# A change to a kernel

A Trainium2 kernel in raw Bass. Each change is traced through the code before it is run; then its result is given, and at the end why.

## The inputs

From the reference program:

~~~python
D_MODEL = 1024
BATCH = 1
SEQ = 256
DEPTH = 2
MLA_HEADS = 8
MLA_NOPE = 64
MLA_ROPE = 32
MLA_QK = MLA_NOPE + MLA_ROPE
MLA_V = 64
MLA_Q_RANK = 384
MLA_KV_RANK = 256
ROPE_BASE = 10000.0
Q_BLOCK = 128
GLA_HEADS = 4
GLA_DK = 64
GLA_DV = 128
GLA_GATE_RANK = 16
GLA_TAU = 16.0
GLA_CHUNK = 64
S5_CH = 512
S5_GROUP = 16
S5_GROUPS = S5_CH // S5_GROUP
S5_STATE = 64
S5_DT_MIN = 0.001
S5_DT_MAX = 0.1
N_BRANCH = 3
BRANCH_W = 512
D_FF = 4 * D_MODEL
EPS = 1e-6
IN_SIZES = (MLA_Q_RANK, MLA_KV_RANK, MLA_ROPE,
            GLA_HEADS * GLA_DK, GLA_HEADS * GLA_DK, GLA_HEADS * GLA_DV, GLA_GATE_RANK, GLA_HEADS * GLA_DV,
            S5_CH,
            N_BRANCH * D_MODEL)
D_IN = sum(IN_SIZES)
DEPTH_2 = 1
HEAD_DIM = 64
HEADS_PER_GROUP = 8
DILATED_GROUPS = ((128, 1), (512, 4), (2048, 16))
N_GROUPS = len(DILATED_GROUPS)
N_ATTN_HEADS = N_GROUPS * HEADS_PER_GROUP
ATTN_W = N_ATTN_HEADS * HEAD_DIM
ATTN_OUT_W = HEADS_PER_GROUP * HEAD_DIM
BLOCK = 128
RMS_EPS = 1e-6
def setup_inputs(seed=0):
    out = dict(first_inputs(seed))
    for name, value in second_inputs(seed + 1).items():
        if name != "x":
            out[name + "_2"] = value
    return out
def setup_inputs(seed=0):
    import zlib
    import numpy as np
    out = dict(_drawn_inputs(seed))
    spreads = {}
    factors = {'mla_q_norm_g': 8.0,
     'mla_kv_norm_g': 8.0,
     'mla_q_head_g': 8.0,
     'mla_k_head_g': 8.0,
     'gla_b_gate': 2.752,
     'gla_out_g': 5.876,
     's5_lam_re': 64.0,
     's5_b_re': 3.423,
     's5_b_im': 3.375,
     's5_c_re': 3.444,
     's5_c_im': 3.448,
     's5_b_glu': 48.772,
     'gate_b': 8.0,
     'rel_bias_table_2': 8.005,
     'b_glu_2': 18.075,
     'b_dw_2': 9.731,
     'b_conv_ln_2': 18.719,
     'b_conv_out_2': 12.407,
     'g_post_ffn_2': 8.524,
     'g_pre_mix_2': 6.216,
     'g_conv_ln_2': 6.663,
     'g_post_mix_2': 7.252}
    for name, (base, spread) in spreads.items():
        noise = np.random.default_rng([zlib.crc32(name.encode()), seed]).standard_normal(out[name].shape)
        drawn = base * np.exp(spread * noise) if base else spread * noise
        out[name] = __import__('jax').numpy.asarray(drawn.astype(out[name].dtype))
    for name, factor in factors.items():
        out[name] = (out[name] * factor).astype(out[name].dtype)
    return out
~~~

## The kernel

This version passes the check below. Parts that the changes do not touch are left out, as marked.

~~~python
import numpy as np
P = 128
T = 256
NT = T // P
DM = 1024
KD = DM // P
DEPTH = 2
HEADS, NOPE, ROPE, VD = 8, 64, 32, 64
QK = NOPE + ROPE
QR, KVR = 384, 256
GH, GDK, GDV, GRANK, CHUNK = 4, 64, 128, 16, 64
S5C, S5G, S5I, S5N = 512, 32, 16, 64
SJ = S5G * S5N // P
FF = 4 * DM
EPS = 1e-6
# ... lines 16 to 31 left out
RING = 3
ROWS = {}
def _rows():
    at = 0
# ... lines 36 to 39 left out
        ROWS[name] = (at, n)
        at += n
    return at
N_ROWS = _rows()
def shape_constants():
    f = np.float32
    parts, where, at = [], {}, 0
    def add(name, a):
        nonlocal at
        full = np.zeros((P, a.shape[1]), f)
        full[:a.shape[0]] = a
        parts.append(full)
        where[name] = (at, a.shape[1])
# ... lines 53 to 58 stand in the diff
    add("keep", np.broadcast_to((np.arange(T) % CHUNK != 0).astype(f), (P, T)).copy())
    pos = np.arange(T, dtype=f)
    inv = (f(10000.0) ** (-np.arange(0, ROPE, 2, dtype=f) / f(ROPE))).astype(f)
    ang = (inv[:, None] * pos[None, :]).astype(f)
    cs = np.zeros((P, T), f)
    sn = np.zeros((P, T), f)
# ... lines 65 to 68 left out
    r = np.zeros((P, ROPE), f)
# ... lines 70 to 72 left out
        r[NOPE + m, h + m] = 1.0
    add("rope_rot", r)
# ... lines 75 to 85 stand in the diff
    def __call__(self, l, k):
        return self.per * l + k + self.base
# ... lines 88 to 113 left out
def build(nc, A, consts_dram, oneh_dram, where, out_dram, scratch):
# ... lines 115 to 121 left out
    A = dict(A, w_in_z=A["w_in"])
# ... lines 123 to 133 left out
    U_Z, U_GV, U_GG, U_UQ, U_UKV, U_QS, U_KS, U_GLU, U_FF = 0, 10, 12, 13, 17, 23, 28, 43, 45
# ... lines 135 to 139 left out
    NU = U_FF + NCH
    PG_BANKS = 3
    PGF = 2
    ctx = ExitStack()
    with ctx:
        def sb(name, shape, dt=f32, c=ctx):
# ... lines 146 to 148 left out
        def sig(name, per, base=0):
            return Signal(sem(name), per, base)
        xt = sb("xt", [P, NT, DM])
# ... lines 152 to 159 left out
        sq = sb("sq", [P, KD, T])
        cst = sb("cst", [P, consts_dram.shape[1]])
# ... lines 162 to 169 left out
        fr = sb("fr", [P, 2, 2, T])
        rows = sb("rows", [P, P])
        cols = sb("cols", [P, P])
        def C(name, p0=0, p1=P):
            at, n = where[name]
# ... lines 175 to 181 left out
        G = sb("G", [P, 3 * KD, T], c=first)
        y_hi = sb("y_hi", [P, 4, T], f32r, c=branch_in)
        y_lo = sb("y_lo", [P, 4, T], f32r, c=branch_in)
# ... lines 185 to 195 left out
        Bn = fr[:, 0, :, :].rearrange("p a (j i) -> p a j i", j=SJ)
        Cn = fr[:, 1, :, :].rearrange("p a (q n) -> p a q n", q=4)
# ... lines 198 to 228 left out
        ps = ctx.enter_context(nc.psum_tensor("ps", [P, 8 * 512], f32))
# ... lines 230 to 239 left out
        def pair(i):
            return bank(i).rearrange("p (a t) -> p a t", a=2)
        PG = [bank(i) for i in range(PG_BANKS)]
# ... lines 243 to 246 left out
        NP = KD // 2
        def piece(x, p):
            return x[:, 2 * p:2 * p + 2, :]
        def tok(x, i):
            return x[:, i // 2, 512 * (i % 2):512 * (i % 2) + 512]
# ... lines 252 to 255 left out
        def ps_piece(p):
            return PAall[:, 2 * T * p:2 * T * p + 2 * T].rearrange("p (a t) -> p a t", t=T)
        def ps_half(k, b):
            at = 2048 * (k - 1) + DM * b
# ... lines 260 to 262 left out
        loaded = [sem(f"loaded{i}") for i in range(RING)]
        def load_sem(l, i):
            return loaded[(NS * l + i) % RING]
        def load_count(l, i):
            return 16 * ((NS * l + i) // RING + 1)
# ... lines 268 to 270 left out
        evac = sig("evac", NU, 1)
        act_step = sig("act_step", STEPS_ACT)
# ... lines 273 to 280 stand in the diff
        norm_ln = sig("norm_ln", 8)
        norm_rs = sig("norm_rs", 4)
        dg_ok = sig("dg_ok", 4)
        ht_ps = sig("ht_ps", 2 * NP)
        tm_out = sig("tm_out", 6)
        mh_ok = sig("mh_ok", NP)
        ml_ok = sig("ml_ok", NP)
        hf_ok = sig("hf_ok", 2 * NP)
        hh_ok = sig("hh_ok", 2 * NP)
        hl_ok = sig("hl_ok", 2 * NP)
# ... lines 291 to 297 stand in the diff
        qk_rs = sig("qk_rs", 2)
        qk_n = sig("qk_n", 2)
# ... lines 300 to 312 left out
        yh_ok = sig("yh_ok", 2)
        yl_ok = sig("yl_ok", 2)
        mg_ok = sig("mg_ok", 3 * NP)
# ... lines 316 to 344 left out
        y_rd = sig("y_rd", 4)
        ge_in = sig("ge_in", 1)
# ... lines 347 to 353 stand in the diff
            return I_FF if c == 0 else I_FF + 4 * c - 2
        def down_at(c):
            return I_FF + 4 * c + (4 if c < NCH - 1 else 2)
        def col(name, i=0, p0=0, p1=P):
            at = ROWS[name][0] + i
            return cols[p0:p1, at:at + 1]
# ... lines 360 to 393 left out
        vec2_in = sig("vec2_in", 0)
# ... lines 395 to 426 left out
        post_ok = sig("post_ok", 0)
# ... lines 428 to 432 left out
        def col2(name, i=0):
            at = ROWS2[name][0] + i
# ... lines 435 to 444 left out
        S_AT, PT_AT = 2048, 3072
        def o2_ps(pr):
            return reverse(PY[:, 0:T].rearrange("p (n c) -> p n c", c=P))
        def norm_rows(act, A_, l, k, b, ready):
            n = 2 * (2 * k + b)
            c = [nt[:, 2 * n + i:2 * n + i + 1] for i in range(4)]
            act.wait_ge(*ready(2 * b))
            A_(tok(sqt, 2 * b), tok(xt, 2 * b), ACT.Square, accum_out=c[0]).then_inc(norm_sq.s, 1)
            act.wait_ge(norm_sq.s, norm_sq(l, n + 1))
            A_(c[1], c[0], ACT.Identity, scale=1.0 / DM, bias=C("eps")).then_inc(norm_ln.s, 1)
            act.wait_ge(*ready(2 * b + 1))
            A_(tok(sqt, 2 * b + 1), tok(xt, 2 * b + 1), ACT.Square, accum_out=c[2]).then_inc(norm_sq.s, 1)
            act.wait_ge(norm_sq.s, norm_sq(l, n + 2))
            act.wait_ge(norm_ln.s, norm_ln(l, n + 1))
            A_(c[3], c[2], ACT.Ln, scale=1.0 / DM, bias=c[1]).then_inc(norm_ln.s, 1)
            act.wait_ge(norm_ln.s, norm_ln(l, n + 2))
            A_(c[3], c[3], ACT.Exp, scale=-0.5).then_inc(norm_rs.s, 1)
            act.wait_ge(norm_rs.s, norm_rs(l, 2 * k + b + 1))
            A_(diag[b], C("ident"), ACT.Copy, scale=c[3]).then_inc(dg_ok.s, 1)
# ... lines 464 to 470 left out
        def norm_lo(dve, stt, l, gain_col, gain, at=0):
            for j in range(KD):
                if j % 2 == 0:
                    dve.wait_ge(hh_ok.s, hh_ok(l, at + j // 2 + 1))
# ... lines 475 to 487 left out
        def merged_hi(act, A_, l, at, p):
            act.wait_ge(hf_ok.s, hf_ok(l, at + p + 1))
            A_(piece(h_hi, p), ps_piece(p), ACT.Copy).then_inc(mh_ok.s, 1)
        def merged(dve, tt, stt, l, first_slab, g, other, at, factor):
            for p in range(NP + 1):
                if p < NP:
                    dve.wait_ge(used.s, used(l, first_slab + p + 1))
                    stt(ps_piece(p), piece(g, p), 1.0, ps_piece(p), ALU.add, ALU.mult).then_inc(mg_ok.s, 1)
                    dve.wait_ge(mg_ok.s, mg_ok(l, at + p + 1))
                    stt(ps_piece(p), ps_piece(p), factor, piece(other, p), ALU.mult, ALU.add).then_inc(hf_ok.s, 1)
                if p:
                    dve.wait_ge(mh_ok.s, mh_ok(l, p))
                    tt(piece(h_lo, p - 1), ps_piece(p - 1), piece(h_hi, p - 1), ALU.subtract).then_inc(ml_ok.s, 1)
        def down(MM, l, w, f, k, first_k, last_k, blocks=(0, 1)):
            by_rows(MM, l, w, f_hi[f], f_lo[f], k, first_k, last_k, ps_tok, blocks)
        def by_rows(MM, l, w, f_h, f_l, k, first_k, last_k, out, blocks=(0, 1)):
# ... lines 504 to 512 left out
                              start=first_k and n == 0, stop=last_k and n == 2, skip_group_check=True)
                    if last_k and n == 2 and 2 * b + h < 3:
                        last.then_inc(tm_out.s, 1)
# ... lines 516 to 534 stand in the diff
                sp.dma_start(tabl[33 * g:33 * g + 32, :], oneh_dram[33 * g:33 * g + 32, 384:408]).then_inc(tab_z.s, 16)
            for g in range(3):
                sp.dma_start(tabl[33 * g + 32:33 * g + 33, :], oneh_dram[33 * g + 32:33 * g + 33, 384:408])\
                    .then_inc(tab_in.s, 16)
            sp.dma_start(wdw, A["w_dw_2"][0]).then_inc(tab_in.s, 16)
        def second_bias(sp):
            for g in range(3):
                sp.dma_start(tabl[33 * g:33 * g + 32, 8 * g:8 * g + 8],
                             A["rel_bias_table_2"][:, 8 * g:8 * g + 8]).then_inc(tab_in.s, 16)
# ... lines 544 to 547 left out
        def sp_second(sp):
            for i in range(N2):
# ... lines 550 to 557 left out
                src = A[w + "_2"][0, r0:r0 + kt * P, c0:c0 + n].rearrange("(k p) n -> p k n", p=P)
                sp.dma_start(slab2(i, raw), src).then_inc(load_sem(L, i), 16)
                if i == J_CO:
                    sp.wait_ge(conv_ok.s, 1)
                    for r, name in enumerate(("g_post_mix_2", "g_post_ffn_2")):
                        spread = bass.AP(A[name].tensor, 0, [[0, P], [1, DM]])
# ... lines 564 to 573 stand in the diff
                if not is_split2(SL2[i]):
                    continue
                pool.wait_ge(hi_done.s, hi_done(L, SPN2[i + 1]))
                pool.wait_ge(used.s, used(L, i - RING + 1))
                nc.gpsimd.tensor_tensor(out=w_lo[(NS * L + i) % RING][:, 0:kt * n], in0=raw[(NS * L + i) % RING][:, 0:kt * n],
                                        in1=w_hi[(NS * L + i) % RING][:, 0:kt * n], op=ALU.subtract).then_inc(lo_done.s, 1)
        def act_second(act):
# ... lines 581 to 583 left out
            def link(ins):
                step[0] += 1
                ins.then_inc(step2_a.s, 1)
                act.wait_ge(step2_a.s, step[0])
            def prep(upto):
                while ready[0] < min(upto, N2):
                    i = ready[0]
                    ready[0] += 1
                    if not is_split2(SL2[i]):
                        continue
                    _, _, kt, _, n = SL2[i]
                    act.wait_ge(load_sem(L, i), load_count(L, i))
                    act.wait_ge(used.s, used(L, i - RING + 1))
                    A_(w_hi[(NS * L + i) % RING][:, 0:kt * n], raw[(NS * L + i) % RING][:, 0:kt * n], ACT.Copy).then_inc(hi_done.s, 1)
            def evacuate(u, last, writes):
                prep(last + RING)
                act.wait_ge(used.s, used(L, last + 1))
                for n, (o, i, f, kw) in enumerate(writes):
                    ins = A_(o, i, f, **kw)
                    if n == len(writes) - 1:
                        ins.then_inc(evac.s, 1)
            def rms(src, n, dst, eps="eps"):
                act.preload_act_table_set("natural_log_exp_and_others")
                link(A_(dst, src, ACT.Ln, scale=1.0 / n, bias=C(eps)))
                return A_(dst, dst, ACT.Exp, scale=-0.5)
            def pre_norm(k):
                for b in range(NT):
# ... lines 611 to 619 stand in the diff
                    if j % 2:
                        ins.then_inc(hh_ok.s, 1)
            def post_norm(k, slab):
                act.preload_act_table_set("natural_log_exp_and_others")
                for b in range(NT):
# ... lines 625 to 645 left out
            for r, (V0, J0, dst) in enumerate(((V_Q, J_Q, q2), (V_K, J_K, k2))):
                for u in range(6):
                    src = PG[(V0 + u) % 3].rearrange("p (n c) -> p n c", c=P)
# ... lines 649 to 657 left out
            A_(rs[:, T:2 * T], PY[:, 0:T], ACT.Copy, scale=1.0 / DM).then_inc(mu_ok.s, 1)
            act.wait_ge(xc_ok.s, 1)
            A_(sq[:, :, :], CA[:, :, :], ACT.Square).then_inc(lsq_ok.s, 1)
# ... lines 661 to 666 left out
            def take_pair(pr):
                act.wait_ge(pv2_ps.s, pr + 1)
                A_(o2_hi[:, pr, :].rearrange("p (n c) -> p n c", c=P), o2_ps(pr), ACT.Copy).then_inc(o2_ok.s, 1)
# ... lines 670 to 672 left out
            for n in range(16):
# ... lines 674 to 677 left out
                A_(PT2[n % 2][:, 0:w], ps[:, PT_AT:PT_AT + w], ACT.Copy).then_inc(pt2_ok.s, 1)
# ... lines 679 to 726 left out
            def link(ins):
                step[0] += 1
                ins.then_inc(step2_d.s, 1)
                dve.wait_ge(step2_d.s, step[0])
            def tt(out, a, b, op):
                return V.tensor_tensor(out=out, in0=a, in1=b, op=op)
            def stt(out, a, s, b, op0, op1):
                return V.scalar_tensor_tensor(out=out, in0=a, scalar=s, in1=b, op0=op0, op1=op1)
# ... lines 735 to 841 left out
        def pe_second(pe):
            MM = nc.tensor.matmul
            ones = C("ones")
# ... lines 845 to 900 left out
            def scores(n):
# ... lines 902 to 906 left out
                for g in range(3):
                    t = (8 * g + h) // 2
                    at = S_AT + w * g
# ... lines 910 to 915 left out
            pe.wait_ge(evac.s, evac(L, V_V + 6))
            scores(0)
            pe.wait_ge(lsq_ok.s, 1)
            sums(sq, KD, PY[:, 0:T]).then_inc(ln_ps.s, 1)
# ... lines 920 to 953 left out
            pe.wait_ge(evac.s, evac(L, V_FF))
# ... lines 955 to 973 left out
        def y_take(dve, l, g, stt):
            dve.wait_ge(y_ps.s, y_ps(l, 2 * g + 2))
            stt(sq[:, g, :], Z[:, Z_SU + g, :], col("s5_d", g), PY[:, 0:T], ALU.mult, ALU.add)\
                .then_inc(y_rd.s, 1)
# ... lines 978 to 1002 stand in the diff
                def load(i):
                    w, r0, kt, c0, n = SLABS[i]
                    src = A[w][one, r0:r0 + kt * P, c0:c0 + n].rearrange("o (k p) n -> (o p) k n", p=P)
                    if i == 2:
                        sp.wait_ge(x_end.s, x_end(l, 0))
                    j = i - RING
                    if j < 0:
                        sp.wait_ge(lo_done.s, lo_done(l - 1, SPN[NS + j + 1]) if l else 1)
                    elif is_split(SLABS[j]):
                        sp.wait_ge(lo_done.s, lo_done(l, SPN[j + 1]))
# ... lines 1013 to 1030 stand in the diff
                            vectors(l + 1)
                        else:
                            second_vectors(sp)
                    if i == I_FF + 12 and l == DEPTH - 1:
# ... lines 1035 to 1046 left out
        def _(pool):
            for l in range(DEPTH):
                for i in range(NS):
# ... lines 1050 to 1053 left out
                    pool.wait_ge(used.s, used(l, i - RING + 1 if l else max(i - RING + 1, 0)))
# ... lines 1055 to 1059 left out
        def _(act):
            step = [0]
            def link(ins, l):
                step[0] += 1
                ins.then_inc(act_step.s, 1)
                act.wait_ge(act_step.s, act_step(l, step[0]))
            A_ = nc.scalar.activation
            act.preload_act_table_set("natural_log_exp_and_others")
            act.wait_ge(consts_in.s, 16)
            for l in range(DEPTH):
                step[0] = 0
                ready = [0]
                def prep(upto):
                    while ready[0] < min(upto, NS):
                        i = ready[0]
                        ready[0] += 1
                        if not is_split(SLABS[i]):
                            continue
                        _, _, kt, _, n = SLABS[i]
                        act.wait_ge(load_sem(l, i), load_count(l, i))
                        act.wait_ge(used.s, used(l, i - RING + 1 if l else max(i - RING + 1, 0)))
                        A_(w_hi[(NS * l + i) % RING][:, 0:kt * n], raw[(NS * l + i) % RING][:, 0:kt * n], ACT.Copy)\
                            .then_inc(hi_done.s, 1)
                def evacuate(u, last, writes):
                    prep(last + RING)
                    act.wait_ge(used.s, used(l, last + 1))
                    for n, (o, i, f, kw) in enumerate(writes):
                        ins = A_(o, i, f, **kw)
# ... lines 1088 to 1096 stand in the diff
                        if j % 2:
# ... lines 1098 to 1105 stand in the diff
                act.wait_ge(cols_ok.s, cols_ok(l, 1))
                h_rounded(0, "norm1_g", 2)
                for u in range(10):
                    n = 2 if u < 9 else 1
                    if u == Z_KPE // 2:
                        wr = [(Z[:, Z_KPE - 1, :], PG[u % PGF][:, 0:T], ACT.Copy, {}),
                              (Z[0:QK, Z_KPE, :], PG[u % PGF][0:QK, T:2 * T], ACT.Copy, {})]
                    else:
                        wr = [(Z[:, 2 * u:2 * u + n, :], PG[u % PGF][:, 0:n * T], ACT.Copy, {})]
                    evacuate(U_Z + u, min(2 * u + 1, 18), wr)
                    if u == 4:
# ... lines 1117 to 1122 stand in the diff
                        A_(SP(P_X2), SS(S_LRE), ACT.Square)
                        at = ROWS["s5_lam_im"][0]
                        A_(SS(S_X3), cols[:, at:at + SJ], ACT.Square)
# ... lines 1126 to 1131 left out
                    if u == 5:
                        act.wait_ge(mat_in.s, mat_in(l, mat_in.per))
                        for r, m in enumerate(("pair", "npair")):
                            for g in range(2):
                                at = where[m][0] + g
                                ins = A_(CC[:, r, :, g, :], Cn[:, r, :, :], ACT.Copy, scale=cst[:, at:at + 1])
                        ins.then_inc(cc_ok.s, 1)
                    if u == 8:
                        act.wait_ge(evac.s, evac(l, 5))
# ... lines 1141 to 1150 left out
                for r, dst in enumerate((BT, CT)):
                    act.wait_ge(bc_ps.s, bc_ps(l, r + 1))
                    src = ps[:, 2048:3072]
                    A_(dst[:, :, :, :].rearrange("p r q n -> p (r q n)"), src, ACT.Copy).then_inc(bc_T.s, 1)
# ... lines 1155 to 1167 left out
                ins.then_inc(evac.s, 1)
                act.wait_ge(evac.s, evac(l, U_GG + 1))
                link(A_(e1[:, :, :], e1[:, :, :], ACT.Exp, scale=-1.0), l)
                A_(e1[:, :, :], e1[:, :, :], ACT.Ln, bias=C("one")).then_inc(gg_ex.s, 1)
# ... lines 1172 to 1183 left out
                def head_rms(k, dst, U):
                    for b in range(4):
                        act.wait_ge(qk_ss.s, qk_ss(l, 4 * k + b + 1))
                        A_(dst[0:QK, 2 * b:2 * b + 2, :].rearrange("p h t -> p (h t)"), PG[(U + b) % PGF][0:QK, :],
                           ACT.Ln, scale=1.0 / QK, bias=C("eps", 0, QK)).then_inc(evac.s, 1)
# ... lines 1189 to 1191 left out
                for s in range(2):
                    for i in range(2):
# ... lines 1194 to 1198 left out
                        A_(ksq[0:NOPE, h:h + 2, :], b, ACT.Square).then_inc(evac.s, 1)
# ... lines 1200 to 1204 left out
                A_(keT.rearrange("p b a c -> p (b a c)"), PO, ACT.Copy).then_inc(keT_ok.s, 1)
                head_rms(1, ksq, U_KS)
                gate(1)
                A_(rr, Z[:, Z_GR:Z_GR + 4, :], ACT.Tanh, scale=0.5).then_inc(gates_t.s, 1)
# ... lines 1209 to 1211 left out
                A_(sq[:, 4:8, :].rearrange("p a t -> p (a t)"), ps[:, 3072:4096], ACT.Square).then_inc(gs_sq.s, 1)
                gate(3)
                for b in range(2):
                    act.wait_ge(gs_ss.s, gs_ss(l, b + 1))
                    A_(o[:, 2 * b:2 * b + 2, :].rearrange("p a t -> p (a t)"), PO,
                       ACT.Ln, scale=1.0 / GDV, bias=C("eps")).then_inc(gs_rd.s, 1)
# ... lines 1218 to 1220 left out
                act.wait_ge(evac.s, evac(l, gate_use(3) + 1))
# ... lines 1222 to 1232 left out
                def take_pair(pr):
                    act.wait_ge(pv_ps.s, pv_ps(l, pr + 1))
                    A_(o_hi[:, pr, :], PO[:, 0:T], ACT.Copy).then_inc(o_pair.s, 1)
                exps(0)
                for n in range(8):
# ... lines 1238 to 1245 left out
                    A_(PTs[n % 2][:, 0:w], PA[3][:, 0:w], ACT.Copy).then_inc(pt_ok.s, 1)
                    if n == 0:
                        act.wait_ge(evac.s, evac(l, gate_use(5) + 1))
                        A_(G[:, KD:KD + 4, :], G[:, KD:KD + 4, :], ACT.Tanh, scale=0.5).then_inc(gates_t.s, 1)
# ... lines 1250 to 1253 left out
                        exps(n + 1)
                take_pair(3)
# ... lines 1256 to 1268 stand in the diff
                    prep(I_OUT + p + 1)
                prep(I_FF)
                for b in range(NT):
                    norm_rows(act, A_, l, 1, b, lambda i: (x_mid.s, x_mid(l, i + 1)))
                    prep(I_FF + 1)
# ... lines 1274 to 1283 left out
        def _(dve):
# ... lines 1285 to 1287 left out
            def link(ins):
                step[0] += 1
                ins.then_inc(dve_step.s, 1)
                dve.wait_ge(dve_step.s, dve_step(lay[0], step[0]))
            def tt(out, a, b, op):
                return V.tensor_tensor(out=out, in0=a, in1=b, op=op)
            def stt(out, a, s, b, op0, op1):
# ... lines 1295 to 1301 stand in the diff
            for l in range(DEPTH):
                step[0] = 0
# ... lines 1304 to 1308 left out
                V.tensor_copy(dtr[:, 2:2 + P].rearrange("j (g n) -> j g n", g=2),
                              dtr[:, 0:2].unsqueeze(2).to_broadcast([SJ, 2, 64])).then_inc(dt_b.s, 1)
                dve.wait_ge(vec_T.s, vec_T(l, 1))
                V.tensor_copy(cols[:, 0:N_ROWS], PY[:, 0:N_ROWS]).then_inc(cols_ok.s, 1)
                V.tensor_copy(SP(P_DT), PY[:, P:P + SJ])
                a = ROWS["gate_b"][0]
                V.tensor_scalar(cols[:, N_ROWS:N_ROWS + 24], PY[:, a:a + 24], 0.5, None, ALU.mult)
                V.tensor_scalar(nb[:, 0:2], PY[:, ROWS["gla_b_gate"][0]:ROWS["gla_b_gate"][0] + 2],
                                -1.0, None, ALU.mult)
                link(V.tensor_scalar(nb[:, 2:6], PY[:, ROWS["s5_b_glu"][0]:ROWS["s5_b_glu"][0] + 4],
# ... lines 1319 to 1324 stand in the diff
                link(V.tensor_scalar(SS(S_LRE), cols[:, a:a + SJ], -1e-4, None, ALU.min))
                mul(SP(P_LR), SS(S_LRE), SP(P_DT))
                mul(SP(P_TH), lim, SP(P_DT))
                link(V.tensor_scalar(SP(P_X0), SP(P_TH), float(1 / (2 * np.pi)), None, ALU.mult))
# ... lines 1329 to 1355 left out
                dve.wait_ge(mat_in.s, mat_in(l, mat_in.per))
# ... lines 1357 to 1370 left out
                for k in range(8):
                    if k == 7:
# ... lines 1373 to 1377 left out
                        ins.then_inc(of_ok.s, 1)
# ... lines 1379 to 1485 left out
                for n in (1, 2):
                    src = d1 if n == 1 else d0[:, 1, :, :]
# ... lines 1488 to 1515 left out
                stt(rr, sq[:, 4:8, :], 0.5, rr, ALU.mult, ALU.mult).then_inc(of_ok.s, 1)
# ... lines 1517 to 1541 left out
                y_, g_ = sq[:, 0:4, :], sq[:, 4:8, :]
                for n in range(8):
# ... lines 1544 to 1547 left out
                    if n == 6:
                        link(V.tensor_scalar(g_, g_, 0.044715, 1.0, ALU.mult, ALU.add))
                        tt(g_, g_, y_, ALU.mult).then_inc(ge_in.s, 1)
# ... lines 1551 to 1562 left out
                    if n == 7:
                        dve.wait_ge(ge_th.s, ge_th(l, 1))
                        stt(y_, g_, 1.0, y_, ALU.add, ALU.mult).then_inc(of_ok.s, 1)
                pair_lo(3)
                gA, gB, gC = (G[:, KD * k:KD * k + KD, :] for k in range(3))
                dve.wait_ge(gates_t.s, gates_t(l, 2))
                for p in range(NP):
# ... lines 1570 to 1587 stand in the diff
                        dve.wait_ge(tm_out.s, tm_out(l, i + 1))
                    else:
                        dve.wait_ge(used.s, used(l, I_OUT + KD))
                    stt(tok(xt, i), ps_out(i), 0.5, tok(xt, i), ALU.mult, ALU.add).then_inc(x_mid.s, 1)
                norm_lo(dve, stt, l, col, "norm2_g", NP)
                for c in range(NCH):
                    f = fr[:, c % 2, :, :]
                    dve.wait_ge(evac.s, evac(l, U_FF + c + 1))
# ... lines 1596 to 1603 left out
                    if l == DEPTH - 1 and c == C_TAB + 1:
                        dve.wait_ge(cols2_ps.s, 1)
                        V.tensor_copy(cols[:, 0:N_ROWS2], PY[:, 256:256 + N_ROWS2]).then_inc(cols2_ok.s, 1)
# ... lines 1607 to 1612 left out
                for i in range(4):
# ... lines 1614 to 1617 left out
                    tt(tok(xt, i), ps_tok(i), tok(xt, i), ALU.add).then_inc(x_end.s, 1)
# ... lines 1619 to 1621 left out
        def _(pe):
# ... lines 1623 to 1633 left out
            def product32(l, i, out, c0, n, x, x0=0, fresh=None):
                w = slab_w(l, i, raw)
                kt = SLABS[i][2]
                for k in range(kt):
                    if fresh is not None and k % 2 == 0:
                        pe.wait_ge(hf_ok.s, hf_ok(l, NP * fresh + k // 2 + 1))
                    last = MM(out, w[:, k, c0:c0 + n], x[:, x0 + k, :], start=k == 0, stop=k == kt - 1)
                return last
            def free(l, u):
                pe.wait_ge(evac.s, evac(l, max(u - PGF + 1, 0)))
            def product(l, i, out, c0, n, x_hi, x_lo, x0=0, fresh=None):
                wh, wl = slab_w(l, i, w_hi), slab_w(l, i, w_lo)
                kt = SLABS[i][2]
                for k in range(kt):
                    if fresh is not None and k % 2 == 0:
                        pe.wait_ge(hl_ok.s, hl_ok(l, NP * fresh + k // 2 + 1))
# ... lines 1650 to 1662 left out
            pe.wait_ge(consts_in.s, 16)
            for l in range(DEPTH):
                ones = C("ones")
# ... lines 1666 to 1669 left out
                def gates(lo, hi):
                    for i in range(lo, hi):
# ... lines 1672 to 1675 left out
                        product32(l, I_GATE + i, pair(u % PGF)[:, i % 2, :], 0, P, hN).then_inc(used.s, 1)
                x_to_h(pe, l, 0, 0)
                pe.wait_ge(vec_in.s, vec_in(l, vec_in.per))
                pe.wait_ge(dt_b.s, dt_b(l, 1))
                nc.tensor.transpose(PY[:, 0:N_ROWS], rows[0:N_ROWS, :], C("ident", 0, N_ROWS)[:, 0:N_ROWS])
# ... lines 1681 to 1686 stand in the diff
                    if t % 2 == 0:
                        free(l, U_Z + t // 2)
                    out = pair((U_Z + t // 2) % PGF)[0:n, t % 2, :]
                    product(l, i, out, 0, n, h_hi, h_lo, fresh=None if t else 0).then_inc(used.s, 1)
                    if t == 11:
                        pe.wait_ge(hf_ok.s, hf_ok(l, NP))
                        pe.wait_ge(lat_sq.s, lat_sq(l, 1))
                        sums(sq, 3, PA[0][:, 0:T])
                        sums(sq[:, 3:5, :], 2, PA[0][:, T:2 * T]).then_inc(lat_ss.s, 1)
# ... lines 1696 to 1708 left out
                def branch(first_slab, x_hi, x_lo, taken):
                    for s in range(4):
                        pe.wait_ge(mg_ok.s, mg_ok(l, taken + s + 1))
# ... lines 1712 to 1723 left out
                pe.wait_ge(of_ok.s, of_ok(l, 1))
# ... lines 1725 to 1935 left out
                pe.wait_ge(of_ok.s, of_ok(l, 3))
# ... lines 1937 to 1947 left out
                pe.wait_ge(evac.s, evac(l, U_FF))
# ... lines 1949 to 1960 left out
                for c in range(NCH):
                    if l == DEPTH - 1 and c == C_TAB:
                        pe.wait_ge(tab_in.s, 16 * 8)
# ... lines 1964 to 1970 stand in the diff
                        nc.tensor.transpose(PY[:, 256:256 + N_ROWS2], rows[0:N_ROWS2, :],
                                            C("ident", 0, N_ROWS2)[:, 0:N_ROWS2]).then_inc(cols2_ps.s, 1)
# ... lines 1973 to 1975 left out
                    for blocks in (((0, 1),) if c < NCH - 1 else ((0,), (1,))):
                        for k in range(2):
# ... lines 1978 to 1984 stand in the diff
ROWS2 = {}
def _rows2():
    at = 0
    for name, n in (("g_pre_mix", 8), ("b_glu", 16), ("b_dw", 8), ("g_conv_ln", 8), ("b_conv_ln", 8),
                    ("b_conv_out", 8), ("g_post_mix", 8), ("g_pre_ffn", 8), ("g_post_ffn", 8)):
        ROWS2[name] = (at, n)
        at += n
    return at
N_ROWS2 = _rows2()
# ... lines 1994 to 2032 left out
def kernel(**inputs):
# ... lines 2034 to 2036 left out
    from concourse.bass_utils import run_bass_kernel_spmd as _run
    nc = _bacc.Bacc("TRN2", target_bir_lowering=False, num_devices=1)
    f32 = _mybir.dt.float32
# ... lines 2040 to 2046 stand in the diff
    out = nc.dram_tensor("out_dram", (1, T, DM), f32, kind="ExternalOutput").ap()
    arrays["distance_table_dram"] = distance_table()
    oneh = nc.dram_tensor("distance_table_dram", (99, 408), f32, kind="ExternalInput").ap()
    scratch = nc.dram_tensor("bias_rows_dram", (24, 384), f32, kind="Internal").ap()
    build(nc, A, consts, oneh, where, out, scratch)
    r = _run(nc, [arrays], core_ids=[0])
    return r.results[0]["out_dram"]
~~~

## The check

Each version is built for the chip and then run in the instruction-level simulator with its race detector on. The run must end, and the outputs must be finite and agree with the reference within bounds. A version can fail by a data race, a semaphore race, a deadlock, NaN or inf, wrong values, a read of memory that it has not written, or a refusal by the build. The simulator fills memory that was never written with NaN and refuses most reads of bytes that still belong to an earlier tile.

## Change 1, to the kernel above

~~~diff
--- before.py
+++ after.py
@@ -53,6 +53,9 @@
         at += a.shape[1]
     i = np.arange(P)
     add("ident", np.eye(P, dtype=f))
+    add("one", np.ones((P, 1), f))
+    add("eps", np.full((P, 1), EPS, f))
+    add("halfpi", np.full((P, 1), np.pi / 2, f))
     add("ones", np.ones((P, P), f))
     add("causal", np.where(i[None, :] <= i[:, None], f(BIG), f(-BIG)).astype(f))
     add("chunk_causal", ((i[:, None] // CHUNK == i[None, :] // CHUNK) & (i[:, None] <= i[None, :])).astype(f))
@@ -75,11 +78,20 @@
     g = (i // S5I) % 2
     add("pair", np.stack([g == 0, g == 1], 1).astype(f))
     add("npair", -np.stack([g == 0, g == 1], 1).astype(f))
-    add("one", np.ones((P, 1), f))
-    add("eps", np.full((P, 1), EPS, f))
-    add("halfpi", np.full((P, 1), np.pi / 2, f))
     second_constants(add)
     return np.concatenate(parts, 1), where
+def packed_vectors(inputs):
+    v = np.zeros((DEPTH, N_ROWS, P), np.float32)
+    for name, (at, n) in ROWS.items():
+        a = np.asarray(inputs[name]).reshape(DEPTH, n, -1)
+        v[:, at:at + n, :a.shape[2]] = a
+    return v
+def packed_matrices(inputs):
+    b = [np.asarray(inputs[k]).reshape(DEPTH, SJ, 2, S5N, S5I).transpose(0, 2, 3, 1, 4).reshape(DEPTH, P, 2 * P)
+         for k in ("s5_b_re", "s5_b_im")]
+    c = [np.asarray(inputs[k]).reshape(DEPTH, 4, 8, S5I, S5N).transpose(0, 2, 3, 1, 4).reshape(DEPTH, P, 2 * P)
+         for k in ("s5_c_re", "s5_c_im")]
+    return np.ascontiguousarray(np.concatenate(b + c, 2))
 class Signal:
     def __init__(self, s, per, base=0):
         self.s, self.per, self.base = s, per, base
@@ -273,8 +285,9 @@
         dve_step = sig("dve_step", STEPS_DVE)
         consts_in = sig("consts_in", 0)
         x_in = [sig(f"x_in{b}", 0) for b in range(NT)]
-        vec_in = sig("vec_in", 16 * (len(ROWS) + 2))
-        mat_in = sig("mat_in", 16 * 6)
+        consts_all = sig("consts_all", 0)
+        vec_in = sig("vec_in", 16 * 3)
+        mat_in = sig("mat_in", 16)
         vec_T = sig("vec_T", 1)
         cols_ok = sig("cols_ok", 1)
         norm_sq = sig("norm_sq", 8)
@@ -291,7 +304,7 @@
         lat_sq = sig("lat_sq", 1)
         lat_ss = sig("lat_ss", 1)
         lat_rs = sig("lat_rs", 1)
-        of_ok = sig("of_ok", 4)
+        of_ok = sig("of_ok", 5)
         k_sq = sig("k_sq", 1)
         kv_ps = sig("kv_ps", 4)
         qk_ss = sig("qk_ss", 8)
@@ -347,7 +360,6 @@
         ge_th = sig("ge_th", 1)
         x_mid = sig("x_mid", NP)
         ff_sq = sig("ff_sq", NCH)
-        rows_zero = sig("rows_zero", 0)
         x_end = sig("x_end", NP, NP)
         stored = sig("stored", 0)
         def up_at(c):
@@ -516,19 +528,17 @@
             if NT - 1 in blocks:
                 last.then_inc(used.s, 1)
         def projection(pe, MM, l, weights):
-            for k in range(KD - RING):
+            for k in range(KD - 2):
                 w = weights(k)
                 if k % 2 == 0:
                     pe.wait_ge(ml_ok.s, ml_ok(l, k // 2 + 1))
                 by_rows(MM, l, w, h_hi, h_lo, k, k == 0, False, ps_out)
             pe.wait_ge(ml_ok.s, ml_ok(l, NP))
             for b in range(NT):
-                for k in range(KD - RING, KD):
+                for k in range(KD - 2, KD):
                     by_rows(MM, l, weights(k), h_hi, h_lo, k, False, k == KD - 1, ps_out, (b,))
         def second_vectors(sp):
-            for name, (at, n) in ROWS2.items():
-                src = A[name + "_2"][0:1].rearrange("o (j p) -> (o j) p", p=P)
-                sp.dma_start(rows[at:at + n, :], src).then_inc(vec2_in.s, 16)
+            sp.dma_start(rows[0:N_ROWS2, :], A["vectors_2"]).then_inc(vec2_in.s, 16)
         def second_tables(sp):
             sp.dma_start(oneh, oneh_dram[:, 0:384]).then_inc(tab_in.s, 16)
             for g in range(3):
@@ -564,10 +574,11 @@
                         sp.dma_start(gp[:, r, :], spread).then_inc(gp_in.s, 16)
                 if i == 2:
                     sp.wait_ge(x_end.s, x_end(L, 0))
-            for b in range(NT):
-                sp.wait_ge(post_ok.s, 4 + 2 * b + 2)
-                sp.dma_start(out_dram[0, P * b:P * b + P, :], xt[:, b, :]).then_inc(stored.s, 16)
-            sp.wait_ge(stored.s, 16 * NT)
+            for i in range(4):
+                sp.wait_ge(post_ok.s, 4 + i + 1)
+                sp.dma_start(out_dram[0, P * (i // 2):P * (i // 2) + P, 512 * (i % 2):512 * (i % 2) + 512], tok(xt, i))\
+                    .then_inc(stored.s, 16)
+            sp.wait_ge(stored.s, 16 * 4)
         def pool_second(pool):
             for i in range(N2):
                 _, _, kt, _, n = SL2[i]
@@ -611,9 +622,8 @@
                     norm_rows(act, A_, L, k - 1, b,
                               lambda i: (x_end.s, x_end(L, i + 1 - NP)) if k == 1 else (post_ok.s, i + 1))
             def h_rounded(k, gain, upto):
+                prep(upto)
                 for j in range(KD):
-                    if j == 4:
-                        prep(upto)
                     if j % 2 == 0:
                         act.wait_ge(ht_ps.s, ht_ps(L, NP * k + j // 2 + 1))
                     ins = A_(h_hi[:, j, :], ps_h(j), ACT.Copy, scale=col2(gain, j))
@@ -978,25 +988,15 @@
         block = ctx.enter_context(nc.Block())
         @block.sync
         def _(sp):
-            sp.wait_ge(rows_zero.s, 1)
-            sp.dma_start(cst[:, :], consts_dram).then_inc(consts_in.s, 16)
-            for b in range(NT):
-                sp.dma_start(xt[:, b, :], A["x"][0, P * b:P * b + P, :]).then_inc(x_in[b].s, 16)
+            sp.dma_start(xt[:, 0, :], A["x"][0, 0:P, :]).then_inc(x_in[0].s, 16)
+            n = where["ones"][0]
+            sp.dma_start(cst[:, 0:n], consts_dram[:, 0:n]).then_inc(consts_in.s, 16)
+            sp.dma_start(xt[:, 1, :], A["x"][0, P:2 * P, :]).then_inc(x_in[1].s, 16)
             for l in range(DEPTH):
                 one = slice(l, l + 1)
                 def vectors(v):
                     one = slice(v, v + 1)
-                    for name, (at, n) in ROWS.items():
-                        src = A[name][one]
-                        if name.startswith("s5_lam"):
-                            src = src.rearrange("o (j g) n -> (o j) (g n)", g=2)
-                        elif name == "s5_d":
-                            src = src.rearrange("o (q g) i -> (o q) (g i)", q=4)
-                        elif "head_g" in name:
-                            pass
-                        else:
-                            src = src.rearrange("o (j p) -> (o j) p", p=P)
-                        sp.dma_start(rows[at:at + n, 0:src.shape[1]], src).then_inc(vec_in.s, 16)
+                    sp.dma_start(rows[0:N_ROWS, :], A["vectors"][v]).then_inc(vec_in.s, 16)
                     sp.dma_start(dtr[:, 0:2], A["s5_log_dt"][one].rearrange("o (j g) -> (o j) g", g=2))\
                       .then_inc(vec_in.s, 16)
                     sp.dma_start(wg, A["gla_w_gate"][one].rearrange("o r n -> (o r) n")).then_inc(vec_in.s, 16)
@@ -1013,18 +1013,14 @@
                     else:
                         sp.wait_ge(used.s, used(l, j + 1))
                     if i == 4:
-                        for r, name in enumerate(("s5_b_re", "s5_b_im")):
-                            for g in range(2):
-                                mat = A[name][one].rearrange("o (j g) n i -> (o g) n j i", g=2)[g]
-                                sp.dma_start(Bn[64 * g:64 * g + 64, r, :, :], mat).then_inc(mat_in.s, 16)
-                        for r, name in enumerate(("s5_c_re", "s5_c_im")):
-                            mat = A[name][one].rearrange("o (q g) i n -> (o g i) q n", q=4)
-                            sp.dma_start(Cn[:, r, :, :], mat).then_inc(mat_in.s, 16)
+                        sp.dma_start(fr[:, :, :, :].rearrange("p a b t -> p (a b t)"), A["matrices"][l])\
+                            .then_inc(mat_in.s, 16)
                     sp.dma_start(slab_w(l, i, raw), src).then_inc(load_sem(l, i), 16)
                 for i in range(NS):
                     load(i)
-                    if i == 1 and l == 0:
+                    if i == 0 and l == 0:
                         vectors(0)
+                        sp.dma_start(cst[:, n:], consts_dram[:, n:]).then_inc(consts_all.s, 16)
                     if i == I_FF + 6:
                         sp.wait_ge(x_mid.s, x_mid(l, 4))
                         if l + 1 < DEPTH:
@@ -1088,9 +1084,8 @@
                         if n == len(writes) - 1:
                             ins.then_inc(evac.s, 1)
                 def h_rounded(k, gain, upto):
+                    prep(upto)
                     for j in range(KD):
-                        if j == 4:
-                            prep(upto)
                         if j % 2 == 0:
                             act.wait_ge(ht_ps.s, ht_ps(l, NP * k + j // 2 + 1))
                         ins = A_(h_hi[:, j, :], ps_h(j), ACT.Copy, scale=col(gain, j))
@@ -1098,8 +1093,10 @@
                             ins.then_inc(hh_ok.s, 1)
                 def x_ready(i):
                     return (x_end.s, x_end(l, i + 1 - NP)) if l else (x_in[i // 2].s, 16)
+                if l:
+                    prep(1)
+                norm_rows(act, A_, l, 0, 0, x_ready)
                 prep(1)
-                norm_rows(act, A_, l, 0, 0, x_ready)
                 act.wait_ge(vec_in.s, vec_in(l, vec_in.per))
                 A_(dtr[:, 0:2], dtr[:, 0:2], ACT.Exp).then_inc(dt_row.s, 1)
                 norm_rows(act, A_, l, 0, 1, x_ready)
@@ -1117,6 +1114,7 @@
                         act.wait_ge(evac.s, evac(l, 5))
                         A_(sq[:, 0:5, :], Z[:, Z_CQ:Z_CQ + 5, :], ACT.Square).then_inc(lat_sq.s, 1)
                     if u == 1:
+                        act.wait_ge(consts_all.s, 16)
                         act.wait_ge(lam_a.s, lam_a(l, 1))
                         A_(SS(S_R), SP(P_LR), ACT.Exp)
                         A_(SP(P_R), SP(P_LR), ACT.Exp)
@@ -1256,13 +1254,13 @@
                 for u in range(2):
                     b = pair((U_GLU + u) % PGF)
                     evacuate(U_GLU + u, I_GLU + u, [
-                        (sq[:, 4 + 2 * u + i, :], b[:, i, :], ACT.Tanh,
+                        (b[:, i, :], b[:, i, :], ACT.Tanh,
                          dict(scale=0.25, bias=nb[:, 2 + 2 * u + i:3 + 2 * u + i])) for i in range(2)])
                 act.preload_act_table_set("natural_log_exp_and_others")
                 prep(I_BRC)
-                act.wait_ge(of_ok.s, of_ok(l, 4))
                 for p in range(2):
-                    A_(y_hi[:, 2 * p:2 * p + 2, :], sq[:, 2 * p:2 * p + 2, :], ACT.Copy).then_inc(yh_ok.s, 1)
+                    act.wait_ge(of_ok.s, of_ok(l, 4 + p))
+                    A_(y_hi[:, 2 * p:2 * p + 2, :], pair((U_GLU + p) % PGF), ACT.Copy).then_inc(yh_ok.s, 1)
                 prep(I_BRC + 4)
                 for p in range(NP):
                     merged_hi(act, A_, l, NP, p)
@@ -1295,7 +1293,6 @@
                 return V.scalar_tensor_tensor(out=out, in0=a, scalar=s, in1=b, op0=op0, op1=op1)
             def split_lo(dst, src, src_hi):
                 return tt(dst, src, src_hi, ALU.subtract)
-            V.memset(rows[:, :], 0.0).then_inc(rows_zero.s, 1)
             for i, s_ in enumerate((lo_done, used, evac) + (x_end,) * x_end.base):
                 V.memset(st[:, i:i + 1], 0.0).then_inc(s_.s, 1)
             dve.wait_ge(consts_in.s, 16)
@@ -1319,6 +1316,7 @@
                                      0.5, None, ALU.mult))
                 dve.wait_ge(cols_ok.s, cols_ok(l, 1))
                 norm_lo(dve, stt, l, col, "norm1_g")
+                dve.wait_ge(consts_all.s, 16)
                 norm_h(dve, V, l, col, "norm1_g")
                 a = ROWS["s5_lam_re"][0]
                 lim = cols[:, ROWS["s5_lam_im"][0]:ROWS["s5_lam_im"][0] + SJ]
@@ -1570,18 +1568,19 @@
                     dve.wait_ge(used.s, used(l, I_BRB + p + 1))
                     stt(piece(gB, p), piece(gB, p), 1.0, ps_piece(p), ALU.add, ALU.mult).then_inc(mg_ok.s, 1)
                 dve.wait_ge(of_ok.s, of_ok(l, 3))
-                dve.wait_ge(evac.s, evac(l, U_GLU + 2))
-                stt(y_, g_, 1.0, y_, ALU.add, ALU.mult).then_inc(of_ok.s, 1)
+                for p in range(2):
+                    b = pair((U_GLU + p) % PGF)
+                    dve.wait_ge(evac.s, evac(l, U_GLU + p + 1))
+                    stt(b, b, 1.0, sq[:, 2 * p:2 * p + 2, :], ALU.add, ALU.mult).then_inc(of_ok.s, 1)
                 for p in range(2):
                     dve.wait_ge(yh_ok.s, yh_ok(l, p + 1))
-                    tt(y_lo[:, 2 * p:2 * p + 2, :], sq[:, 2 * p:2 * p + 2, :], y_hi[:, 2 * p:2 * p + 2, :],
+                    tt(y_lo[:, 2 * p:2 * p + 2, :], pair((U_GLU + p) % PGF), y_hi[:, 2 * p:2 * p + 2, :],
                        ALU.subtract).then_inc(yl_ok.s, 1)
                 for p in range(NP):
                     dve.wait_ge(used.s, used(l, I_BRA + p + 1))
-                    stt(piece(gA, p), piece(gA, p), 1.0, ps_piece(p), ALU.add, ALU.mult).then_inc(mg_ok.s, 1)
-                    dve.wait_ge(mg_ok.s, mg_ok(l, NP + p + 1))
-                    ins = tt(piece(gB, p), piece(gB, p), piece(gA, p), ALU.add)
-                link(ins)
+                    link(stt(ps_piece(p), piece(gA, p), 1.0, ps_piece(p), ALU.add, ALU.mult))
+                    tt(piece(gB, p), ps_piece(p), piece(gB, p), ALU.add).then_inc(mg_ok.s, 1)
+                dve.wait_ge(mg_ok.s, mg_ok(l, 2 * NP))
                 merged(dve, tt, stt, l, I_BRC, gC, gB, 2 * NP, 0.25)
                 for i in range(4):
                     if i < 3:
@@ -1681,6 +1680,7 @@
                 nc.tensor.transpose(PY[:, P:P + SJ], dtr[:, 2:2 + P], C("ident", 0, SJ)[:, 0:SJ])\
                     .then_inc(vec_T.s, 1)
                 x_to_h(pe, l, 0, 1)
+                pe.wait_ge(consts_all.s, 16)
                 for t, (c0, n) in enumerate(Z_COLS):
                     i = I_Z + t
                     weights(l, i)
@@ -1964,7 +1964,7 @@
                         MM(PY[0:24, 0:384], tabl, oneh, start=True, stop=True).then_inc(brow_ps.s, 1)
                     if l == DEPTH - 1 and c == C_TAB + 1:
                         pe.wait_ge(brow_ok.s, 1)
-                        pe.wait_ge(vec2_in.s, 16 * len(ROWS2))
+                        pe.wait_ge(vec2_in.s, 16)
                         for j in range(KD):
                             nc.tensor.transpose(PY[:, CONVW * j:CONVW * j + CONVW], wdw[:, P * j:P * j + P],
                                                 C("ident", 0, CONVW)[:, 0:CONVW])
@@ -1978,7 +1978,7 @@
                             down(MM, l, weights(l, down_at(c) + k), c % 2, k, c == 0 and k == 0,
                                  c == NCH - 1 and k == 1, blocks)
             pe_second(pe)
-STEPS_ACT, STEPS_DVE = 5, 208
+STEPS_ACT, STEPS_DVE = 5, 211
 TWO_PI = (6.28125, 0.0019350051879882812, 3.019915981956753e-07)
 HD2, ATTN_W, CONVW, FFN2 = 64, 1536, 31, 2816
 EPS_LN = 1e-5
@@ -2040,7 +2040,16 @@
     table, where = shape_constants()
     arrays, A = {"shape_constants_dram": table}, {}
     consts = nc.dram_tensor("shape_constants_dram", table.shape, f32, kind="ExternalInput").ap()
+    packed = set(ROWS) | {name + "_2" for name in ROWS2} - {"g_post_mix_2", "g_post_ffn_2"}
+    packed |= {"s5_b_re", "s5_b_im", "s5_c_re", "s5_c_im"}
+    laid_out = {"vectors": packed_vectors(inputs), "matrices": packed_matrices(inputs),
+                "vectors_2": _np.concatenate([_np.asarray(inputs[name + "_2"]).reshape(-1, P) for name in ROWS2])}
+    for name, a in laid_out.items():
+        arrays[f"{name}_dram"] = a
+        A[name] = nc.dram_tensor(f"{name}_dram", a.shape, f32, kind="ExternalInput").ap()
     for name in _INS + _INS2:
+        if name in packed:
+            continue
         a = _np.ascontiguousarray(inputs[name])
         arrays[f"in_{name}_dram"] = a
         A[name] = nc.dram_tensor(f"in_{name}_dram", a.shape, _mybir.dt.from_np(a.dtype), kind="ExternalInput").ap()
~~~

### Trace

1. Hunks in order.
 - Constants: "one", "eps", "halfpi" move up behind "ident"; `packed_vectors` and `packed_matrices` are new.
 - Signals: `consts_all` new, `vec_in` per 48, `mat_in` per 16, `of_ok` per 5, `rows_zero` gone.
 - `projection`: the tail of slabs taken block by block goes from 3 to 2.
 - `second_vectors`: one DMA into `rows[0:N_ROWS2]`.
 - Output: four half-row stores on `post_ok`/`stored`.
 - Both `h_rounded`: `prep(upto)` moves ahead of the loop.
 - SP start: `cst` split at `n`; one `rows` DMA; one `fr` DMA; `vectors(0)` after slab 0.
 - ACT start: `prep(1)` after the first `norm_rows` in layer 0; wait on `consts_all` at u == 1.
 - GLU: tanh, product, `y_hi`, `y_lo` now work in PSUM `pair((U_GLU + p) % PGF)`.
 - DVE: rows memset gone; `consts_all` wait; BRA merge through `ps_piece`; STEPS_DVE 211.
 - PE: `consts_all` wait, `vec2_in` wait of 16.
 - Host: `packed` names get no DRAM tensor.

2. Split constants. Offsets: ident 0..127, one 128, eps 129, halfpi 130, ones 131, so `n` = 131. `load` assigns its own local `n`, so `cst[:, n:]` in the outer body still sees 131. Is a later constant read before `consts_all`? ACT's first norm reads eps and ident, which lie in the first part. Its "pair" read at u == 5 follows the wait at u == 1. PE's early transposes use ident; `sums` with `ones` at t == 11 follows `pe.wait_ge(consts_all.s, 16)`. DVE waits before `norm_h`; its printed work before that uses `PY`, `dtr`, `cols`. Lines 1304 to 1308 and the body of `x_to_h` are left out. SP reaches the second constant DMA after `load(0)` and `vectors(0)`, gated only by `lo_done` ≥ 1, which a DVE memset provides. No cycle.

3. Rows without a memset. Is a byte of `rows` read unwritten? PE transposes `rows[0:N_ROWS, :]`, and the single DMA writes all N_ROWS x 128, with host zeros behind the 96-wide head gains. The row order is the `ROWS` order by `at`. Second part: 8+16+7*8 = 80 rows, concatenated in `ROWS2` order, each reshaped to (-1, 128); PE reads `rows[0:N_ROWS2, :]`. `vec_in` gets rows, `dtr`, `wg`: 3 x 16 = 48, and layer 1 waits for 96; `vec2_in` gets 16. Counts agree. The layer-1 rewrite waits for `x_mid(l, 4)`, long after the transpose that gave `cols`.

4. Matrices. For B, (SJ, 2, 64, 16) transposed gives partition (g n) and columns (j i), as `Bn[64 * g:..., r, j, i]` had; 16 x 16 = 256 columns. For C, (4, 8, 16, 64) gives (g i) and (q n), 256 columns. Concatenated: b_re, b_im, c_re, c_im = 1024 columns, equal to `fr` as (a b t), with `Bn` = `fr[:, 0]` and `Cn` = `fr[:, 1]`. One DMA gives 16 per layer. Layer 1's slab 4 comes after slab 2's `x_end(l, 0)` wait, so the old FF use of `fr` is over.

5. Missing DRAM names. `-` binds before `|`, so only the second set loses `g_post_mix_2` and `g_post_ffn_2`; these still get tensors, and `A[name].tensor` is read for exactly these. The printed uses of `s5_log_dt`, `gla_w_gate`, `w_dw_2`, `rel_bias_table_2` are not row names on the printed evidence. The list of `ROWS` is left out, but the old loop loaded exactly its names.

6. Projection. First loop k = 0..5 waits `ml_ok` 1, 2, 3 at k = 0, 2, 4; k = 5 uses the piece holding slices 4 and 5, covered by 3. Then `ml_ok` NP, and k = 6, 7 for each block. With RING 3 two held slabs fit; `used` increments once a slab, at block 1. `tm_out` still comes at k == 7. No index is skipped.

7. `prep` moved ahead. Could `prep(upto)` now wait for something that needs the h columns not yet written? For layer start, upto is 2: slabs 0 and 1 need `used(1, -2)` and `used(1, -1)` in layer 1, met by layer 0's slabs. In the other calls upto is left out. The old place, after j = 3, already needed everything in `prep` to happen with only half of h; the `used` of the first slab that reads the new h requires all eight k of its product, so no `used` waited for there could depend on those four copies. Moving it four copies earlier adds no dependence. The layer-0 `prep(1)` after the first norm waits for slab 0's load and for `used` ≥ 1, which a DVE memset provides.

8. GLU in PSUM. U_GLU 43 takes bank 1, 44 takes bank 0. ACT's tanh for 43 waits `used`, writes in place, and `evac` rises on its last write. DVE for p = 0 waits `evac(l, U_GLU + 1)` = unit 43 done, then `stt(b, b, 1.0, sq...)`: one PSUM tensor input, which is what the Trainium skill's PSUM page allows VectorE, with an fp32 output. Collision question: DVE on bank 1 runs while ACT works on bank 0; DVE on bank 0 waits for evac of 44. ACT's `y_hi` p = 0 reads bank 1 after `of_ok` 4, while DVE is on bank 0; p = 1 reads bank 0 after `of_ok` 5. `y_lo` p waits `yh_ok(l, p + 1)`, and by then ACT is off that bank. Every bank has one engine at a time.

9. Does PE overwrite these banks before `y_lo` reads them? The next unit is U_FF = 45, bank 1; its `free` asks only `evac(l, 44)`, which does not cover `y_lo`. However, FF products need norm2's h, which needs `x_mid`, after the merge, which DVE does behind `y_lo`. The projection into `ps_out` waits `ml_ok` 1, also behind it. BRA goes to `ps_piece`, separate from the gate banks by name; some of its wait lines are left out. The chain closes through the BRC product's need for `y_lo`.

10. `of_ok` counts per layer: k == 7 gives 1, rr gives 2, n == 7 gives 3, GLU gives 4 and 5. Waits 1, 3, 4, 5 agree with per 5. `sq[:, 4:8]` is no longer written by the GLU tanh, and `g_` is no longer read there.

11. BRA merge. `link(stt(ps_piece(p), gA, 1.0, ps_piece(p)))` then `tt` with gB: one PSUM input each. `link` waits for the stt, so the read is ordered. Is gB from the BRB loop known complete? The old direct `mg_ok` wait is gone, but PE's `branch` waits `mg_ok(l, taken + s + 1)` before overwriting the piece, and DVE waits on that slab's `used`, so gB piece p is done. BRC's PE write waits `mg_ok` NP + s + 1, now raised by the tt, after the last read of the piece. `mg_ok` total stays 4+4+4 = 12. Before `merged`, `mg_ok(l, 2 * NP)` covers the last gB. Links: minus 1, plus 4, so 208 becomes 211, matching.

12. Output. `post_ok` 4+i+1 for i = 0..3 ends at 8, the old last value; the norm's `(post_ok.s, i + 1)` shows one increment per half tile in order for the first pass. The second pass's order is left out. DRAM slices match `tok`; `stored` totals 64.

13. Weighing: no count, bank or unwritten byte fails in the printed lines. The riskiest access is the in-place GLU in banks 1 and 0; it is closed by `evac(l, U_GLU + p + 1)`, `of_ok(l, 4 + p)` and `yh_ok(l, p + 1)`. Residual doubt sits in left-out lines that might read a late constant early. The forecast is a pass.

Verdict before the run: it passes the check (chance of passing: 85 in 100).

### Result

The version passed the check. It also gave the right result on a Trainium2 chip.

## Why change 1 passed

A near version failed with a semaphore race:

~~~text
SemaphoreRace: Activation (I-2054) waits for semaphore $109 consts_in >= 16, which can be met by SP (I-53) (incremented it to 16) and also by SP (I-60) (incremented it to 32): on hardware the wait may pass after either.
~~~

From that version to this one:

~~~diff
--- before.py
+++ after.py
@@ -286,4 +286,5 @@
         consts_in = sig("consts_in", 0)
         x_in = [sig(f"x_in{b}", 0) for b in range(NT)]
+        consts_all = sig("consts_all", 0)
         vec_in = sig("vec_in", 16 * 3)
         mat_in = sig("mat_in", 16)
@@ -1020,5 +1021,5 @@
                     if i == 0 and l == 0:
                         vectors(0)
-                        sp.dma_start(cst[:, n:], consts_dram[:, n:]).then_inc(consts_in.s, 16)
+                        sp.dma_start(cst[:, n:], consts_dram[:, n:]).then_inc(consts_all.s, 16)
                     if i == I_FF + 6:
                         sp.wait_ge(x_mid.s, x_mid(l, 4))
@@ -1114,5 +1115,5 @@
                         A_(sq[:, 0:5, :], Z[:, Z_CQ:Z_CQ + 5, :], ACT.Square).then_inc(lat_sq.s, 1)
                     if u == 1:
-                        act.wait_ge(consts_in.s, 32)
+                        act.wait_ge(consts_all.s, 16)
                         act.wait_ge(lam_a.s, lam_a(l, 1))
                         A_(SS(S_R), SP(P_LR), ACT.Exp)
@@ -1316,5 +1317,5 @@
                 dve.wait_ge(cols_ok.s, cols_ok(l, 1))
                 norm_lo(dve, stt, l, col, "norm1_g")
-                dve.wait_ge(consts_in.s, 32)
+                dve.wait_ge(consts_all.s, 16)
                 norm_h(dve, V, l, col, "norm1_g")
                 a = ROWS["s5_lam_re"][0]
@@ -1680,5 +1681,5 @@
                     .then_inc(vec_T.s, 1)
                 x_to_h(pe, l, 0, 1)
-                pe.wait_ge(consts_in.s, 32)
+                pe.wait_ge(consts_all.s, 16)
                 for t, (c0, n) in enumerate(Z_COLS):
                     i = I_Z + t
~~~

The riskiest point is the table `cst`, now loaded by two DMAs that can be in flight together. The first, `cst[:, 0:n]`, raises `consts_in` by 16; the second, `cst[:, n:]`, is issued after `vectors(0)` and raises `consts_all` by 16. Each semaphore has one increment in the printed code, so a wait for 16 on either can be met only by its own DMA.

The near version put both DMAs on `consts_in`. Its message says that Activation's `consts_in >= 16` can be met by SP I-53, reaching 16, and also by SP I-60, reaching 32; these are the two constant loads, the only increments of `consts_in` in that version's printed code. The DMA page gives the chip's reason: completion is not FIFO per issuing engine, and two DMAs in flight that share a semaphore can fill the count with each other's engine increments. The wait could then pass before ident and eps have fully landed.

The split also needs the early readers to stay below `n`. "ident", "one", "eps" and "halfpi" now precede "ones", so `norm_rows` uses only the first part. Later readers wait: `act.wait_ge(consts_all.s, 16)` at `u == 1`, `dve.wait_ge(consts_all.s, 16)` before `norm_h`, and `pe.wait_ge(consts_all.s, 16)` before the `Z_COLS` loop.

The trace in hindsight. The forecast was right. Step 2 decided it by coverage: offsets 0..127, 128, 129, 130, hence `n` = 131, and a wait before the later constants on each engine. It did not ask whether both loads could share a semaphore, the fault that the near version had; step 1's "`consts_all` new" only names the separation. Step 13 ranked the in-place GLU as riskiest; its `evac`, `of_ok` and `yh_ok` waits hold in the printed lines. Steps 2, 5, 7, 9 and 12 rested partly on left-out lines, as each says; step 3 did so too, without saying it, since the list of `ROWS` is left out. The passing run settles the doubt about late constants read early for the simulator, and the correct chip run agrees for that run.

To carry over. When one DMA load is split into two that can be in flight together, and a wait is to count only one of them, give each its own semaphore, and check that every reader waits for the part holding its bytes.
